# A change to a kernel

A Trainium2 kernel in raw Bass. Each change is traced through the code before it is run; then its result is given, and at the end why.

## The inputs

From the reference program:

~~~python
D_MODEL = 1024
BATCH = 1
SEQ = 256
DEPTH = 1
GRID_W = 64
CTX_LEN = 256
MIX_W = D_MODEL
F_GROUPS = 4
F_DIM = D_MODEL // 8
FOURIER_W = F_GROUPS * F_DIM
GDN_HEADS = 4
GDN_DK = D_MODEL // 8
GDN_DV = D_MODEL // 8
QK_W = GDN_HEADS * GDN_DK
V_W = GDN_HEADS * GDN_DV
IN_W = FOURIER_W + 2 * QK_W + 2 * V_W + 4 * GDN_HEADS
SHORT_CONV = 3
CHUNK = 64
D_FF = ((8 * D_MODEL // 3 + 127) // 128) * 128
EPS = 1e-6
DEPTH_2 = 2
N_MIXERS = 2
N_LAYERS_A = (DEPTH_2 + 1) // 2
N_LAYERS_B = DEPTH_2 // 2
PLE_DIM = 256
CONV_A_WIDTH = 3
D_RNN = D_MODEL
LRU_BLOCK = 256
N_LRU_BLOCKS = D_RNN // LRU_BLOCK
CONV_B_WIDTH = 4
RG_C = 8.0
N_GROUPS = 4
EXPERTS_PER_GROUP = 8
N_EXPERTS = N_GROUPS * EXPERTS_PER_GROUP
TOP_K = 2
D_EXPERT = 512
ROUTE_BLOCK = 128
_drawn_inputs = setup_inputs
def setup_inputs(seed=0):
    out = dict(first_inputs(seed))
    for name, value in second_inputs(seed + 1).items():
        if name != "x":
            out[name + "_2"] = value
    return out
def setup_inputs(seed=0):
    import zlib
    import numpy as np
    out = dict(_drawn_inputs(seed))
    spreads = {}
    factors = {'b_rgate_b_2': 59.177,
     'b_igate_b_2': 31.412,
     'b_router_group_2': 5.198,
     'b_router_expert_2': 4.119,
     'norm_ple_2': 3.757,
     'b_ple_gate_2': 31.043}
    for name, (base, spread) in spreads.items():
        noise = np.random.default_rng([zlib.crc32(name.encode()), seed]).standard_normal(out[name].shape)
        drawn = base * np.exp(spread * noise) if base else spread * noise
        out[name] = __import__('jax').numpy.asarray(drawn.astype(out[name].dtype))
    for name, factor in factors.items():
        out[name] = (out[name] * factor).astype(out[name].dtype)
    return out
~~~

## The kernel

This version passes the check below. Parts that the changes do not touch are left out, as marked.

~~~python
import math
import numpy as np
import concourse.bass as bass
from concourse import mybir
F32 = mybir.dt.float32
F32R = mybir.dt.float32r
I32 = mybir.dt.int32
U32 = mybir.dt.uint32
ALU = mybir.AluOpType
ACT = mybir.ActivationFunctionType
AX = mybir.AxisListType.X
P = 128
D = 1024
KT = D // P
SEQ = 256
NH = SEQ // P
# ... lines 17 to 21 left out
EPS = 1e-6
RG_C = 8.0
# ... lines 24 to 38 stand in the diff
    f"{n}_and_others" for n in ("natural_log_exp", "silu", "sigmoid", "gelu_apprx_tanh", "exp", "sqrt"))
BANKS = 4
LOG1P = [1.0 / (2 * i + 1) for i in range(8)]
def layout(items):
    at, out = 0, {}
# ... lines 44 to 47 left out
PARAMS, PARAMS_N = layout([
    ("c", 16), ("b_ada", 48), ("g_pre_mix", 8), ("g_post_mix", 8), ("g_pre_ffn", 8), ("g_post_ffn", 8),
# ... lines 50 to 56 stand in the diff
])
MASKS, MASKS_N = layout([("neg", 2 * P)])
# ... lines 59 to 72 left out
def expert_loads(place):
    return len(range(place, EXPERT_CHUNKS, EXPERT_SLOTS))
def place_of(q):
    quad, at = divmod(q, 3 * TOGETHER)
    return quad, *divmod(at, TOGETHER)
def in_parts(quad, kind):
    return quad == QUADS - 1 if kind == 2 else quad == 0
def consumed_by(layer, q):
    quad, kind, y = place_of(q)
    n = layer * QUADS + quad + 1
    if kind == 2:
        return "down_mm", 2 * n
    if in_parts(quad, kind) and y < TOGETHER - 1:
        return "part_mm", (2 * layer + kind) * (TOGETHER - 1) + y + 1
    return ("gate_mm", "up_mm")[kind], n
def plan():
    first, n, use, at = {}, 0, {}, 0
# ... lines 90 to 99 left out
    for c, last in enumerate((4, 8, 10, 12, 14)):
# ... lines 101 to 112 left out
    for layer in range(2):
# ... lines 114 to 121 left out
    loads, until, turn = [0] * RING, {}, 0
# ... lines 123 to 125 left out
    for name, count, _ in DENSE:
        moe = name.startswith("moe")
        for c in range(RING if moe else count):
# ... lines 129 to 138 left out
                r, turn = (LOAD_SLOTS - 1, 0)[c], 1
            else:
                r, turn = turn % LOAD_SLOTS, turn + 1
            until[r] = held_until.get((n, r), until.get(r))
            slot[n], arrival[n], load_after[n] = r, 16 * (loads[r] + 1), until.get(r)
            loads[r] += expert_loads(EXPERT_RINGS.index(r)) if moe else 1
            until[r] = free[n]
            if name in SPLIT and n not in whole:
                r = LOAD_SLOTS + len(splits) % 2
                high_slot[n], high_after[n] = r, held_until.get((n, r), until.get(r))
                until[r] = free[n]
# ... lines 150 to 171 left out
SEMAPHORES = [
# ... lines 173 to 177 left out
    "gate_cols", "gc_exp", "kk_mm", "g_rows", "b_rows", "g_diff", "g_masked", "decay", "qd_exp", "att_exp",
    "at_ready", "qk_mm", "att_ready", "solved", "tt_zero", "diag_act", "diag_pool", "scaled_v", "qd_ready",
# ... lines 180 to 186 stand in the diff
    "part_mm", "down_half", "w_high", "w_low", "w_low_dve", "x_high", "prod_ready", "y_ready", "cat_gated", "lru_mul",
] + [f"slot_full{r}" for r in range(RING)] + ["odd_full0", "odd_full1", "spare_full", "halves_full"] + [f"dense_free{b}" for b in range(BANKS)] \
  + [f"ov_{what}{layer}" for layer in range(2) for what in ("full", "gu", "sg", "hh", "t", "ht", "down", "add")]
def build(nc, t):
    S = {name: nc.alloc_semaphore(name) for name in SEMAPHORES}
# ... lines 192 to 194 left out
        at = nc.sbuf_base - 4 * int(np.prod(shape[1:]))
        rounded[tensor.name] = nc.alloc_sbuf_tensor_at(f"{name}_rounded", shape, F32R, offset=at)
        return tensor
    def rv(ap):
        return bass.AP(rounded[ap.tensor.name], ap.offset, ap.ap)
    ring = [both_ways(f"ring{r}", [P, CHUNK]) for r in range(RING)]
    bank = [nc.alloc_psum_tensor(f"bank{b}", [P, 512], F32) for b in range(8)]
    hT = nc.alloc_sbuf_tensor("hT", [P, KT, SEQ], F32)
    xn = both_ways("xn", [P, KT, 2, SEQ])
    params = both_ways("params", [P, PARAMS_N])
# ... lines 205 to 208 left out
    spare = both_ways("spare", [P, CHUNK])
    flag = nc.alloc_sbuf_tensor("flag", [P, 1], I32)
    def par(name, a=0, size=None):
        at, n = PARAMS[name]
        return params[:, at + a:at + (n if size is None else a + size)]
    def con(name):
        at, n = CONSTS[name]
        return consts[:, at:at + n]
    def wk(name, size=None, off=0):
        at, n = WORK[name]
        return work[:, at + off:at + off + (size or n)]
    def flat(at, n):
        assert at + n <= WORK_N
        return work[:, at:at + n]
    ident, ones, strict = con("ident"), con("ones"), con("strict")
# ... lines 224 to 288 left out
    y_low = [sq1[:, 2 * x:2 * x + 2] for x in range(2)]
    weighed, slot_w = flat(5632, 256), flat(7600, 1)
# ... lines 291 to 298 stand in the diff
    rstd_tok = flat(7340, 2)
    rstd_sb = flat(19552, SEQ)
    def rt(at, n):
        return flat(6728 + at, NH * n).rearrange("p (u c) -> p u c", u=NH)
# ... lines 303 to 306 left out
    def ple_y(layer, b):
        if b == 0:
            return flat(6400, 2 * 1208).rearrange("p (k t) -> p k t", k=2)[:, :, 0:SEQ]
        return pT[:, layer] if b == 1 else sq1[:, 2 * b:2 * b + 2]
# ... lines 311 to 315 left out
    th, gi = ([flat(8192 + 1024 * (2 * i + d), 6144).rearrange("p (f k t) -> p f k t", f=6, k=4)[:, 0:5:4] for d in range(2)]
# ... lines 317 to 325 left out
    yh = flat(4096, 2048).rearrange("p (k t) -> p k t", k=KT)
    xh = sq1
# ... lines 328 to 334 stand in the diff
    def expert_arrived(eng, layer, q):
        place = q % EXPERT_SLOTS
        r = EXPERT_RINGS[place]
        if r is None:
            before = layer * sum(transfers(x) for x in range(place, EXPERT_CHUNKS, EXPERT_SLOTS))
        else:
            before = ARRIVAL[FIRST[f"moe{layer}"] + r] // 16 - 1
        eng.wait_ge(S[expert_slots[place][1]], 16 * (before + sum(transfers(x) for x in range(place, q + 1, EXPERT_SLOTS))))
    def expert_columns(q, at, n):
        parts = expert_slots[q % EXPERT_SLOTS][0]
        size = CHUNK // len(parts)
        return parts[at // size][:, at % size:at % size + n]
    def arrived(eng, n, half=1):
        if n in HALVED and half == 0:
            eng.wait_ge(S["half_full"], 16 * (HALVED.index(n) + 1))
# ... lines 350 to 360 left out
    def _(sp):
        def load(n, src, size):
            if LOAD_AFTER[n]:
                sem, value = LOAD_AFTER[n]
                sp.wait_ge(S[sem], value)
            sp.dma_start(ring[SLOT[n]][:, 0:size], src).then_inc(S[f"slot_full{SLOT[n]}"], 16)
        sp.dma_start(ctxT, t["ctx"]).then_inc(S["token_load"], 16)
        sp.dma_start(hT[:], t["x"]).then_inc(S["token_load"], 16)
        seen = 0
        for name, count, size in DENSE:
            base = FIRST[name]
            if not name.startswith("moe"):
                if name == "w_out_b":
                    up = t["w_up"][1].rearrange("e (p j) f -> e p (j f)", j=KT)
                    sp.wait_ge(S["dense_full"], USE["in_b"] + 2)
                    sp.dma_start(spare[:].rearrange("p (e c) -> p e c", e=TOGETHER),
                                 up[0:TOGETHER][:, :, 0:CHUNK // 4].rearrange("e p c -> p e c")).then_inc(S["spare_full"], 16)
# ... lines 378 to 385 left out
            def expert(q, only=None):
                quad, kind, y = place_of(q)
                parts, full = expert_slots[q % EXPERT_SLOTS]
                first, size = quad * TOGETHER, CHUNK // len(parts)
                if (quad, kind) == (QUADS - 1, 2) and y > 1:
                    columns = weights[kind][first:first + TOGETHER].rearrange("e p (j n) -> e p j n", j=4)[:, :, 2:4, 512 * (y - 2):512 * (y - 1)]
                    for e in range(TOGETHER):
                        sp.dma_start(expert_columns(q, CHUNK // 4 * e, CHUNK // 4).rearrange("p (j n) -> p j n", j=2), columns[e])\
                            .then_inc(S[full], 16)
                    return
                for x, out in enumerate(parts):
                    if only not in (None, x):
                        continue
                    if in_parts(quad, kind):
                        n = TOGETHER // len(parts)
                        columns = slice(CHUNK // 4 * y, CHUNK // 4 * y + CHUNK // 4)
                        sp.dma_start(out.rearrange("p (e c) -> p e c", e=n),
                                     weights[kind][first + n * x:first + n * x + n][:, :, columns].rearrange("e p c -> p e c")).then_inc(S[full], 16)
                    else:
                        sp.dma_start(out, weights[kind][first + y][:, size * x:size * x + size]).then_inc(S[full], 16)
            def load_embedding():
                sp.wait_ge(*((S["h_ready"], KT), (S["dense_full"], USE["out_b"]))[layer])
                sp.dma_start(ple_w, t["dense"][N_DENSE + layer][:, 0:2 * D]).then_inc(S["ple_w_load"], 16)
            def released_slots(places):
                for p in places:
                    name, value = LOAD_AFTER[base + EXPERT_RINGS[p]]
                    sp.wait_ge(S[name], value)
                    expert(p)
            if layer == 0:
                load_embedding()
# ... lines 416 to 435 stand in the diff
                    sp.wait_ge(S["route_ready"], layer + 1)
                    over = sp.value_load(flag[0:1, 0:1], min_val=0, max_val=1)
                    with sp.If(over > 0):
                        with sp.Fori(0, E) as e:
                            sp.wait_ge(S[f"ov_down{layer}"], e * 4 + 1)
                            for r, w in ((1, gate), (3, up)):
                                sp.dma_start(ring[r][:], w[e]).then_inc(S[f"ov_full{layer}"], 16)
# ... lines 443 to 448 stand in the diff
            n = FIRST[f"ple{layer}"]
            sp.wait_ge(S[LOAD_AFTER[n][0]], LOAD_AFTER[n][1])
            for (a, b), full in zip(parts_of(n), ("half_full", f"slot_full{SLOT[n]}")):
                sp.dma_start(ring[SLOT[n]][:, a:b], t["dense"][seen][:, a:b]).then_inc(S[full], 16)
        for half in range(2):
            part = slice(4 * half, 4 * half + 4)
            sp.wait_ge(S["fin_ready"], half + 1)
            sp.dma_start(t["out"][:, part], yT[:, part]).then_inc(S["out_store"], 16)
        sp.wait_ge(S["out_store"], 32)
    @block.tensor
    def _(pe):
        mm = nc.tensor.matmul
        count = {}
        def signal(ins, name):
            ins.then_inc(S[name], 1)
            count[name] = count.get(name, 0) + 1
            return count[name]
# ... lines 466 to 482 left out
        def dense_split(use, tiles, x, ready=None, n_k=KT, width=512):
# ... lines 484 to 521 left out
        def projection(stage, chunk, uses, x, ready, ahead=None, between=None, step=None, together=0):
            def tiles(b):
                return USE[stage] + b, [(FIRST[chunk] + b // 2, (2 * b + i) % 4) for i in range(2)]
# ... lines 525 to 529 left out
        def sum_squares(tiles=range(KT), squared=sq1):
# ... lines 531 to 698 left out
        for s in range(2):
            for pair in range(2):
                pe.wait_ge(S[("p5_act", "p5_dve")[pair]], s + 1)
# ... lines 702 to 731 left out
        def key_weights(n):
            for d in range(2):
                e, u = 2 * n + d, token_of(n, d)
                pe.wait_ge(S["egk_ready"], EGK_ORDER.index(e) + 1)
# ... lines 736 to 789 left out
        xs = [xnT[:, k] for k in range(KT)]
# ... lines 791 to 794 left out
        def norm_input(tiles=range(KT), squared=sq1):
# ... lines 796 to 809 left out
        w_r = par("w_router").rearrange("p (l k c) -> p l k c", l=2, k=KT)
        def token_sums(tiles):
            for k in tiles:
                if k % 2 == 0:
                    pe.wait_ge(S["sq_ready"], 4 * (count["norms"] + 1) + k // 2 + 1)
                for u in range(NH):
                    last = mm(bank[5][:, u:u + 1], sq1[:, k, P * u:P * u + P], ones[:, 0:1], start=k == u == 0,
                              stop=k == KT - 1 and u == 1)
            if tiles[-1] == KT - 1:
                signal(last, "ss_ready")
                count["norms"] += 1
# ... lines 821 to 827 stand in the diff
        def routing_ahead(layer):
            token_sums(early)
            router(layer, early)
# ... lines 831 to 840 stand in the diff
                released(pe, moe.last_use[layer] - 3 + m)
                for i in range(4):
                    last = nc.tensor.transpose(bank[m][:, P * i:P * i + P],
# ... lines 844 to 872 stand in the diff
                    out = bank[2 + k // 4][:, P * (k % 4):P * (k % 4) + P]
                    for u in range(NH):
                        last = mm(out, xtok[:, u, k], rv(oneh[:, u].rearrange("p x s -> p (x s)")).bitcast(F32),
                                  start=u == 0, stop=u == NH - 1)
                return last
            def gather(i):
                pe.wait_ge(S["onehot"], done + i + 1)
                gathered().then_inc(S["gather_mm"], 1)
            def overflow(over):
                with pe.If(over > 0):
# ... lines 883 to 906 left out
                    pe.wait_ge(S[f"ov_add{layer}"], 6 * E + 1)
                    gathered().then_inc(S[f"ov_gu{layer}"], 1)
                    pe.wait_ge(S[f"ov_add{layer}"], 6 * E + 2)
                    nc.tensor.nop()
            def scatter(i, parts=range(4)):
                pe.wait_ge(S["y_low"], done + layer + i + 1)
                pe.wait_ge(S["chosen"], done + i + 1)
                for q in parts:
# ... lines 915 to 922 left out
                    for x in range(2):
                        at = P * (2 * q + x) % 512
                        rest = y_low[q // 2][:, at // SEQ, at % SEQ:at % SEQ + P]
                        mm(b[:, SEQ * x:SEQ * x + SEQ], rv(y_high[q // 2][:, at:at + P]), rv(chosen), start=True, stop=False)
                        last = mm(b[:, SEQ * x:SEQ * x + SEQ], rv(rest), rv(chosen), start=False, stop=True)
# ... lines 928 to 935 stand in the diff
                return slice(SLOTS * y, SLOTS * y + SLOTS)
            def up_or_gate(i, kind, out, sem):
                first, parts = (3 * i + kind) * TOGETHER, in_parts(i, kind)
                for k in range(KT):
                    if parts and k % 2 == 0:
# ... lines 941 to 950 left out
            def down(i, half, j):
                first, parts = (3 * i + 2) * TOGETHER, in_parts(i, 2)
# ... lines 953 to 967 left out
            for i in range(QUADS):
                pe.wait_ge(S["xg_act"], done + i + 1)
                pe.wait_ge(S["xg_dve"], done + i + 1)
                if i == QUADS - 1:
# ... lines 972 to 977 stand in the diff
                    gather(i + 1)
                if i:
# ... lines 980 to 986 stand in the diff
                if i:
# ... lines 988 to 990 left out
                for u in range(NH):
# ... lines 992 to 1039 left out
        moe.last_use = [USE["out_a"] + 3, USE["out_b"] + 3]
# ... lines 1041 to 1090 left out
    def bc(ap, shape):
        for _ in range(len(shape) - len(ap.shape)):
            ap = ap.unsqueeze(len(ap.shape))
        return ap.to_broadcast(shape)
    @block.scalar
    def _(act):
        count = {}
        def signal(ins, name):
            ins.then_inc(S[name], 1)
            count[name] = count.get(name, 0) + 1
            return count[name]
        def after(ins):
            act.wait_ge(S["act_step"], signal(ins, "act_step"))
        def free(ins, use):
            ins.then_inc(S[f"dense_free{use % BANKS}"], 1)
        def full(use):
            act.wait_ge(S["dense_full"], use + 1)
# ... lines 1108 to 1112 left out
        def squares(src, waits, out=sq1, sums=bank[4][:, 0:SEQ], rstd=bank[5][:, 0:SEQ]):
            functions(LN_EXP)
            for i, (sem, value) in enumerate(waits):
# ... lines 1116 to 1135 left out
        def scaled_input(at=None, out=xh):
# ... lines 1137 to 1155 left out
        act.dma_start(params[:], t["params"]).then_inc(S["param_load"], 16)
# ... lines 1157 to 1165 left out
        for i in range(4):
            pair = slice(2 * i, 2 * i + 2)
# ... lines 1168 to 1201 left out
        signal(act.activation(gtmp[1], gtmp[1], ACT.Exp, scale=-1.0), "ab_act")
# ... lines 1203 to 1334 left out
        for i in range(4):
# ... lines 1336 to 1338 left out
            pair = slice(2 * i, 2 * i + 2)
# ... lines 1340 to 1344 left out
        act.activation(rstd_sq, rstd_sb, ACT.Exp, scale=-1.0)
        signal(act.activation(rstd_sb, rstd_sb, ACT.Exp, scale=-0.5), "rstd_ready")
# ... lines 1347 to 1358 left out
        released(act, USE["in_a"] + 11)
        high(yh[:, 6:8], yT[:, 6:8])
# ... lines 1361 to 1395 stand in the diff
                if i == QUADS - 1:
                    with act.If(over > 0):
                        with act.Fori(0, E) as e:
                            for u in range(NH):
                                act.wait_ge(S[f"ov_gu{layer}"], e * 4 + (u * 2 + 2))
                                act.activation(sg, bank[0][:], ACT.Silu).then_inc(S[f"ov_sg{layer}"], 1)
                                act.wait_ge(S[f"ov_t{layer}"], e * 2 + u + 1)
                                act.activation(hidT, bank[4][:], ACT.Copy).then_inc(S[f"ov_ht{layer}"], 1)
# ... lines 1404 to 1409 stand in the diff
                    act.wait_ge(S["gather_mm"], done + i + 2)
                    act.activation(xg[:, 0:4], bank[2][:], ACT.Copy).then_inc(S["xg_act"], 1)
                act.wait_ge(S["t_mm"], done + i + 1)
                act.activation(hidT, bank[4][:], ACT.Copy).then_inc(S["ht_sb"], 1)
                act.wait_ge(S["pwt_mm"], done + i + 1)
                act.activation(weighed, bank[4][:, 0:SEQ], ACT.Identity, accum_out=slot_w).then_inc(S["slot_w"], 1)
                act.wait_ge(S["slot_w"], done + i + 1)
                for half in range(2):
                    act.wait_ge(S["down_mm"], 2 * (done + i) + half + 1)
                    act.activation(rv(y_high[half]), bank[6 + half][:], ACT.Identity, scale=slot_w).then_inc(S["y_high"], 1)
# ... lines 1420 to 1425 left out
        def ple(layer):
# ... lines 1427 to 1432 left out
            for b in range(4):
# ... lines 1434 to 1438 left out
                pair = slice(2 * b, 2 * b + 2)
# ... lines 1440 to 1456 left out
        signal(act.activation(nlt[1], nlt[1], ACT.Exp, scale=-1.0), "lru_exp")
# ... lines 1458 to 1469 left out
        for half in range(2):
# ... lines 1471 to 1491 left out
            for b in range(2):
                pair = slice(4 * half + 2 * b, 4 * half + 2 * b + 2)
# ... lines 1494 to 1502 left out
    def _(pool):
        pool.memset(wk("S", KT * 32), 0.0).then_inc(S["zeroed"], 1)
        n_split = [0]
        def split_low(chunks):
            for _ in range(chunks):
                n = SPLITS[n_split[0]]
                for i, (a, b) in enumerate(parts_of(n)):
# ... lines 1510 to 1513 left out
                    pool.tensor_tensor(rv(w), w, rv(high_store[HIGH_SLOT[n]][:, a:b]), ALU.subtract).then_inc(S["w_low"], 1)
# ... lines 1515 to 1523 left out
        for e in range(8):
# ... lines 1525 to 1529 left out
            pool.tensor_tensor(x, x, heads(neg[:, 0]), (ALU.add, ALU.subtract)[d]).then_inc(S["g_masked"], 1)
# ... lines 1531 to 1559 left out
        for e in range(6):
            d, u = e % 2, token_of(e // 2, e % 2)
            pool.tensor_tensor(kd[:, e], ktok[:, u], bc(kdc[:, d, u], shape), ALU.mult).then_inc(S["kd_ready"], 1)
        for e in EGK_ORDER:
            d, u = e % 2, token_of(e // 2, e % 2)
            pool.tensor_tensor(egk[d][:, u], ktok[:, u], bc(begc[:, d, u], shape), ALU.mult).then_inc(S["egk_ready"], 1)
# ... lines 1566 to 1571 stand in the diff
                    pool.wait_ge(S["pwt_mm"], done + i)
                for u in range(NH):
                    last = pool.tensor_tensor(onehw[:, u], rv(oneh[:, u]),
                                              bc(wgt[:, u, TOGETHER * i:TOGETHER * i + TOGETHER], [P, TOGETHER, SLOTS]), ALU.mult)
# ... lines 1576 to 1578 left out
    def _(dve):
        v = nc.vector
        count = {}
        def signal(ins, name):
            ins.then_inc(S[name], 1)
            count[name] = count.get(name, 0) + 1
            return count[name]
        def after(ins):
            dve.wait_ge(S["dve_step"], signal(ins, "dve_step"))
        def free(ins, use):
            ins.then_inc(S[f"dense_free{use % BANKS}"], 1)
        def full(use):
            dve.wait_ge(S["dense_full"], use + 1)
            return bank[use % BANKS]
# ... lines 1593 to 1601 left out
        def weights_low(n, halves=(0, 1)):
            for half in halves:
# ... lines 1604 to 1608 left out
                v.tensor_tensor(rv(w), w, rv(high_store[HIGH_SLOT[n]][:, a:b]), ALU.subtract).then_inc(S["w_low_dve"], 1)
# ... lines 1610 to 1898 left out
        for j in range(KT):
# ... lines 1900 to 1906 left out
            if j % 2:
                n = USE["in_a"] + 3 * (j // 2) + 2
                x = full(n)
                pair = slice((j - 1) % 4, (j - 1) % 4 + 2)
# ... lines 1911 to 1920 left out
        def add_output(stage, layer):
            for b in range(4):
                n = USE[stage] + b
                x = full(n)
                pair = slice(2 * b, 2 * b + 2)
                free(v.tensor_tensor(hT[:, pair], hT[:, pair], x[:].rearrange("p (k t) -> p k t", k=2), ALU.add), n)
                released(dve, n)
                for k in (2 * b, 2 * b + 1):
                    signal(v.tensor_scalar(xnT[:, k], hT[:, k], par("norm_ffn", 8 * layer + k, 1), None, ALU.mult), "xn_ready")
# ... lines 1930 to 1982 stand in the diff
            after(v.tensor_tensor(rt(196, 1), rt(194, 1), rt(62, 1), ALU.mult))
            after(v.tensor_tensor(rt(198, 1), rt(196, 1), rt(190, 1), ALU.mult))
# ... lines 1985 to 2001 stand in the diff
            def take():
                gathered(4).then_inc(S["xg_dve"], 1)
            def overflow(over):
                with dve.If(over > 0):
                    dve.wait_ge(S["onehot_w"], done + QUADS)
                    dve.wait_ge(S["xg_act"], done + QUADS)
                    v.memset(rt(604, 1), 0.0).then_inc(S[f"ov_down{layer}"], 1)
                    with dve.Fori(0, E) as e:
                        dve.wait_ge(S[f"ov_full{layer}"], e * 48 + 48)
                        for u in range(NH):
                            v.memset(rv(oneh[:, 1 - u]).bitcast(F32), 0.0)
                            v.tensor_copy(rv(oneh[:, u]), ident.rearrange("p (x s) -> p x s", x=TOGETHER)).then_inc(S[f"ov_add{layer}"], 1)
# ... lines 2014 to 2028 left out
                    dve.wait_ge(S[f"ov_add{layer}"], 6 * E)
                    select(QUADS - 1, f"ov_add{layer}")
                    dve.wait_ge(S[f"ov_gu{layer}"], 4 * E + 1)
# ... lines 2032 to 2034 left out
            def add(i, parts=range(4)):
                if done + i:
                    dve.wait_ge(S["scat_add"], 4 * (done + i))
                for q in parts:
                    dve.wait_ge(S["scat_mm"], 4 * (done + i) + q + 1)
                    pair = slice(2 * q, 2 * q + 2)
# ... lines 2041 to 2044 left out
            dve.wait_ge(S["route_ready"], layer + 1)
            over = dve.value_load(flag[0:1, 0:1], min_val=0, max_val=1)
            for i in range(QUADS):
# ... lines 2048 to 2063 left out
                v.tensor_scalar(rv(chosen), weighed, 0.0, None, ALU.is_gt).then_inc(S["chosen"], 1)
# ... lines 2065 to 2073 left out
        def ple(layer):
# ... lines 2075 to 2085 left out
            for b in range(4):
                n = USE[f"ple{layer}"] + b
                x = full(n)
                pair = slice(2 * b, 2 * b + 2)
                g = gsb[:, pair]
                free(v.tensor_tensor(g, x[:].rearrange("p (k t) -> p k t", k=2), rstd_sb.unsqueeze(1).to_broadcast([P, 2, SEQ]), ALU.mult), n)
                dve.wait_ge(S["gate_ready"], 8 * layer + b + 1)
# ... lines 2093 to 2145 left out
        def scans(j):
# ... lines 2147 to 2151 left out
            dve.wait_ge(S["gate_ready"], 4 + j // 2 + 1)
# ... lines 2153 to 2184 left out
def tiles(w):
    k, n = w.shape
    return np.ascontiguousarray(w.reshape(k // P, P, n).transpose(1, 0, 2))
def columns(v):
    v = v.reshape(-1, P)
    return np.ascontiguousarray(v.T)
def constants():
# ... lines 2192 to 2195 left out
    parts = {
# ... lines 2197 to 2210 left out
def kernel(**inputs):
# ... lines 2212 to 2215 left out
    each = lambda v: np.broadcast_to(v.reshape(1, -1), (P, v.size))
    w_in, conv = a["w_in"][0], a["w_qkv_conv"][0]
    both = np.stack([a["c"][0], a["c_ctx"]], 1)
    parts = {
        "c": tiles(both), "b_ada": columns(a["b_ada"]), "g_pre_mix": columns(a["g_pre_mix"]),
        "g_post_mix": columns(a["g_post_mix"]), "g_pre_ffn": columns(a["g_pre_ffn"]),
        "g_post_ffn": columns(a["g_post_ffn"]), "w_ab": tiles(w_in[:, 2560:]),
        "conv": conv.reshape(3, 12, P).transpose(2, 1, 0), "a_log": each(a["a_log"]), "dt_bias": each(a["dt_bias"]),
        "g_gdn": columns(a["g_gdn"]), "w_dwc": a["w_dwc"].reshape(9, FT, P).transpose(2, 1, 0),
        "norm_mix": columns(a["norm_mix_2"]), "conv_a": a["conv_a_2"].reshape(3, KT, P).transpose(2, 1, 0),
        "conv_b": a["conv_b_2"].reshape(4, KT, P).transpose(2, 1, 0), "conv_bias": columns(a["conv_bias_b_2"]),
# ... lines 2227 to 2237 stand in the diff
        return [tiles(w[:, n:n + width]).reshape(P, -1) for n in range(0, w.shape[1], width)]
    def tile_order(w, order):
        return np.concatenate([w[:, P * i:P * i + P] for i in order], 1)
# ... lines 2241 to 2269 left out
~~~

## The check

Each version is built for the chip and then run in the instruction-level simulator with its race detector on. The run must end, and the outputs must be finite and agree with the reference within bounds. A version can fail by a data race, a semaphore race, a deadlock, NaN or inf, wrong values, a read of memory that it has not written, or a refusal by the build. The simulator fills memory that was never written with NaN and refuses most reads of bytes that still belong to an earlier tile.

## Change 1, to the kernel above

~~~diff
--- before.py
+++ after.py
@@ -24,15 +24,17 @@
 N_GROUPS = 4
 PER_GROUP = 8
 E = N_GROUPS * PER_GROUP
+LOGITS = 8 + E
 DE = 512
 SLOTS = 32
 TOGETHER = P // SLOTS
 QUADS = E // TOGETHER
 EXPERT_CHUNKS = 3 * E
+EMBEDS = 5
 RING = 6
 LOAD_SLOTS = 4
 EXPERT_SLOTS = 10
-EXPERT_RINGS = (0, 1, None, None, None, None, 2, 4, 3, 5)
+EXPERT_RINGS = (0, 1, None, None, None, 5, 2, 4, 3, None)
 CHUNK = 4096
 NEG = -1e30
 LN_EXP, SILU, SIGMOID, GELU, EXP, SQRT = (
@@ -50,7 +52,7 @@
     ("w_ab", KT * 16), ("conv", 12 * 3), ("a_log", 8), ("dt_bias", 8), ("g_gdn", 1), ("w_dwc", FT * 9),
     ("norm_mix", 16), ("conv_a", 8 * 3), ("conv_b", 8 * 4), ("conv_bias", 8), ("b_rg", 16), ("b_ig", 16),
     ("lam", 16), ("norm_ffn", 16), ("norm_ple", 16), ("b_ple", 16), ("norm_final", 8),
-    ("w_router", 2 * KT * 36), ("b_router", 2 * 36),
+    ("w_router", 2 * KT * LOGITS), ("b_router", 2 * LOGITS),
 ])
 CONSTS, CONSTS_N = layout([
     ("ident", P), ("upper", P), ("lower", P), ("strict", P), ("ones", P), ("sel", P), ("iota", SLOTS), ("iota1", SLOTS), ("eps", 1),
@@ -180,7 +182,7 @@
     "kd_ready", "egk_ready", "p5_mm", "p5_act", "p5_dve", "p5x_mm", "p5x_act", "p5x_dve", "p6_mm", "p6_act", "p6_dve",
     "p6x_mm", "tt_act", "tt_dve", "w_mm", "w_sb", "vn_mm", "vn_sb", "o_mm", "ds_mm", "s_ready",
     "o_sq", "o_ss", "o_rstd", "cat_ready", "conv_ready", "ffn_silu", "c_sb",
-    "tok_mm", "tok_sb", "gate_ready", "mask_ready", "lg_mm", "lg_sb", "lg_cols", "route_dve", "route_act", "rank_mm", "route_ready",
+    "tok_mm", "tok_sb", "gate_ready", "mask_ready", "lg_mm", "route_dve", "route_act", "rank_mm", "route_ready",
     "onehot", "onehot_w", "gather_mm", "xg_act", "xg_dve", "gate_mm", "up_mm", "sg_sb", "hh_sb", "t_mm", "ht_sb",
     "down_mm", "y_high", "y_low", "pwt_mm", "chosen", "slot_w", "scat_mm", "scat_add",
     "ple_w_load", "half_full", "ple_mm", "ple_sb", "emb_ready", "lru_log", "lru_r", "lru_exp", "lru_var", "lru_sqrt", "fin_ready",
@@ -291,8 +293,7 @@
     chosen = flat(7344, 256)
     oneh = flat(5888, 256).rearrange("p (u x s) -> p u x s", u=NH, x=TOGETHER)
     onehw = flat(6144, 256).rearrange("p (u x s) -> p u x s", u=NH, x=TOGETHER)
-    lgT = flat(6400, 256)
-    lg = flat(6656, 72).rearrange("p (u c) -> p u c", u=NH)
+    lg = flat(6656, NH * LOGITS).rearrange("p (u c) -> p u c", u=NH)
     rankm = flat(7928, NH * E).rearrange("p (u e) -> p u e", u=NH)
     wgt = flat(7996, NH * E).rearrange("p (u e) -> p u e", u=NH)
     wov = flat(8064, NH * E).rearrange("p (u e) -> p u e", u=NH)
@@ -328,7 +329,7 @@
     ov_y = [flat(8192 + 512 * x, 512) for x in range(2)]
     odd = [flat(8192 + CHUNK * x, CHUNK) for x in range(2)]
     halves = [xnT.rearrange("p k t -> p (k t)"), ple_w]
-    others = {2: ([odd[0]], "odd_full0"), 3: ([odd[1]], "odd_full1"), 4: ([spare[:]], "spare_full"), 5: (halves, "halves_full")}
+    others = {2: ([odd[0]], "odd_full0"), 3: ([odd[1]], "odd_full1"), 4: ([spare[:]], "spare_full"), 9: (halves, "halves_full")}
     expert_slots = [([ring[r][:]], f"slot_full{r}") if r is not None else others[p] for p, r in enumerate(EXPERT_RINGS)]
     def transfers(q):
         return TOGETHER if q >= EXPERT_CHUNKS - 2 else len(expert_slots[q % EXPERT_SLOTS][0])
@@ -416,20 +417,18 @@
                 sp.wait_ge(S["h_ready"], 2 * KT)
                 for q in (2, 3, 4):
                     expert(q)
-                released_slots((0, 1, 6, 7, 8, 9))
+                released_slots((0, 1, 6, 7, 8, 5))
             else:
                 released_slots((0, 1))
                 load_embedding()
-                released_slots((8, 9))
+                released_slots((8, 5))
                 sp.wait_ge(S["lru_mul"], 4)
                 expert(2)
                 sp.wait_ge(S["lru_mul"], KT)
                 expert(3)
                 released_slots((6, 7))
             sp.wait_ge(S["tok_mm"], 4 * (layer + 1))
-            expert(5, 0)
-            sp.wait_ge(S["ple_mm"], 4 * (layer + 1))
-            expert(5, 1)
+            expert(9, 0)
             by_tile = t["w_down"][layer].rearrange("e (j p) f -> e p j f", p=P)
             for q in range(EXPERT_SLOTS, EXPERT_CHUNKS):
                 if place_of(q) == (QUADS - 1, 0, 0):
@@ -443,6 +442,9 @@
                             sp.dma_start(ring[5][:].rearrange("p (j f) -> p j f", j=4), by_tile[e]).then_inc(S[f"ov_full{layer}"], 16)
                         sp.wait_ge(S[f"ov_down{layer}"], 4 * E + 1)
                         sp.nop()
+                if q == EXPERT_SLOTS + TOGETHER:
+                    sp.wait_ge(S["ple_mm"], EMBEDS * (layer + 1))
+                    expert(9, 1)
                 name, value = consumed_by(layer, q - EXPERT_SLOTS)
                 sp.wait_ge(S[name], value)
                 expert(q)
@@ -821,7 +823,9 @@
         def router(layer, tiles):
             for k in tiles:
                 pe.wait_ge(S["xn_ready"], KT * n_normed[0] + k + 1)
-                last = mm(bank[7][0:36, 0:SEQ], w_r[:, layer, k], xs[k], start=k == 0, stop=k == KT - 1)
+                for u in range(NH):
+                    last = mm(bank[6][:, LOGITS * u:LOGITS * u + LOGITS], xs[k][:, P * u:P * u + P], w_r[:, layer, k],
+                              start=k == u == 0, stop=k == KT - 1 and u == 1)
             if tiles[-1] == KT - 1:
                 signal(last, "lg_mm")
                 n_normed[0] += 1
@@ -831,10 +835,10 @@
         projection("out_a", "w_out_a", 4, [[x[:, k] for k in range(KT)] for x in (yh, yT)], ("y_ready", 1),
                    lambda: routing_ahead(0))
         def moe(layer):
-            def embedded(b, n):
-                for i in range(2):
+            def embedded(n, *columns):
+                for i, j in enumerate(columns):
                     for k in range(2):
-                        at = D * k + P * (2 * b + i)
+                        at = D * k + P * j
                         last = mm(bank[n][:, SEQ * i:SEQ * i + SEQ], ple_w[:, at:at + P], pT[:, layer, k], start=k == 0, stop=k == 1)
                 signal(last, "ple_mm")
             def tokens(m):
@@ -844,29 +848,20 @@
                                                xnT[:, 4 * (m % 2) + i, P * (m // 2):P * (m // 2) + P], ident)
                 signal(last, "tok_mm")
             router(layer, (4, 5))
-            tokens(0)
             token_sums(late)
             router(layer, (6, 7))
-            tokens(1)
-            pe.wait_ge(S["lg_sb"], layer + 1)
-            for u in range(NH):
-                last = nc.tensor.transpose(bank[6][:, 36 * u:36 * u + 36], lgT[0:36, P * u:P * u + P], ident[0:36, 0:36])
-            signal(last, "lg_cols")
-            tokens(2)
-            tokens(3)
+            for m in range(4):
+                tokens(m)
             pe.wait_ge(S["mask_load"], 32)
             pe.wait_ge(S["ple_w_load"], 16 * (layer + 1))
-            embedded(2, 4)
-            embedded(0, 7)
+            embedded(4, 4)
             pe.wait_ge(S["mask_ready"], layer + 1)
             m0, m1 = rt(240, E)[:, 0], rt(240, E)[:, 1]
             mm(bank[5][:, 0:E], strict, m0, start=True, stop=True)
             mm(bank[5][:, E:2 * E], ones, m0, start=True, stop=False)
-            mm(bank[5][:, E:2 * E], strict, m1, start=False, stop=True)
-            mm(bank[5][:, 2 * E:3 * E], ones, m0, start=True, stop=False)
-            signal(mm(bank[5][:, 2 * E:3 * E], ones, m1, start=False, stop=True), "rank_mm")
-            pe.wait_ge(S["tok_sb"], 4 * layer + 1)
-            embedded(3, 0)
+            signal(mm(bank[5][:, E:2 * E], strict, m1, start=False, stop=True), "rank_mm")
+            mm(bank[7][:, 0:E], ones, m0, start=True, stop=False)
+            signal(mm(bank[7][:, 0:E], ones, m1, start=False, stop=True), "rank_mm")
             done = layer * QUADS
             def gathered():
                 for k in range(KT):
@@ -928,8 +923,7 @@
                     last.then_inc(S["scat_mm"], 1)
             pe.wait_ge(S["tok_sb"], 4 * (layer + 1))
             gather(0)
-            embedded(1, 6)
-            pe.wait_ge(S["ple_sb"], 4 * layer + 3)
+            embedded(6, 5)
             pe.wait_ge(S["route_ready"], layer + 1)
             over = pe.value_load(flag[0:1, 0:1], min_val=0, max_val=1)
             def slots(y):
@@ -972,6 +966,11 @@
                     overflow(over)
                 up_or_gate(i, 0, bank[0], "gate_mm")
                 up_or_gate(i, 1, bank[1], "up_mm")
+                if i == 0:
+                    pe.wait_ge(S["ple_sb"], EMBEDS * layer + 2)
+                    embedded(7, 0, 1)
+                    embedded(4, 6, 7)
+                    embedded(6, 2, 3)
                 if i < QUADS - 1:
                     if i > 1:
                         pe.wait_ge(S["scat_add"], 4 * (done + i - 1))
@@ -980,7 +979,7 @@
                     pe.wait_ge(S["chosen"], done + i)
                 pe.wait_ge(S["hh_sb"], done + i + 1)
                 if i == 0:
-                    pe.wait_ge(S["ple_sb"], 4 * layer + 4)
+                    pe.wait_ge(S["ple_sb"], EMBEDS * (layer + 1))
                 for j in range(4):
                     ins = nc.tensor.transpose(bank[4][:, P * j:P * j + P], hh[:, j:DE:4], ident)
                 ins.then_inc(S["t_mm"], 1)
@@ -1361,35 +1360,29 @@
         split_next()
         def moe(layer):
             squares(hT, uses_free(USE[("out_a", "out_b")[layer]]), sums=bank[5][:, 0:NH], rstd=rstd_tok)
-            def embedded(b, n):
-                act.wait_ge(S["ple_mm"], 4 * layer + (2, 0, 3, 1).index(b) + 1)
-                signal(act.activation(ple_y(layer, b), bank[n][:].rearrange("p (k t) -> p k t", k=2), ACT.Copy), "ple_sb")
-            act.wait_ge(S["lg_mm"], layer + 1)
-            signal(act.activation(lgT[0:36, :], bank[7][0:36, 0:SEQ], ACT.Copy), "lg_sb")
+            def embedded(nth, n, *columns):
+                act.wait_ge(S["ple_mm"], EMBEDS * layer + nth)
+                a, e = columns[0], columns[-1] + 1
+                signal(act.activation(ple_y(layer, a // 2)[:, a % 2:a % 2 + e - a],
+                                      bank[n][:, 0:SEQ * (e - a)].rearrange("p (k t) -> p k t", k=e - a), ACT.Copy), "ple_sb")
             act.wait_ge(S["rstd_ready"], count["rstd_ready"])
             def tokens(m):
                 act.wait_ge(S["tok_mm"], 4 * layer + m + 1)
                 x = bank[m][:].rearrange("p (f k) -> p k f", k=KT)
                 part = (slice(None), m // 2, slice(None), slice(64 * (m % 2), 64 * (m % 2) + 64))
                 signal(act.activation(xtok[part], x, ACT.Identity, scale=rstd_tok[:, m // 2:m // 2 + 1]), "tok_sb")
-            tokens(0)
-            act.wait_ge(S["route_dve"], 2 * layer + 1)
+            for m in range(4):
+                tokens(m)
+            act.wait_ge(S["route_dve"], layer + 1)
             for u in range(NH):
-                last = act.activation(rt(52, 4)[:, u], lg[:, u, 0:4], ACT.Exp, bias=rt(50, 1)[:, u], accum_out=rt(60, 1)[:, u])
-            signal(last, "route_act")
-            tokens(1)
-            tokens(2)
-            act.wait_ge(S["route_dve"], 2 * layer + 2)
+                act.activation(rt(52, 4)[:, u], lg[:, u, 0:4], ACT.Exp, bias=rt(50, 1)[:, u], accum_out=rt(60, 1)[:, u])
             signal(act.activation(rt(190, 1), rt(188, 1), ACT.Exp), "route_act")
-            tokens(3)
-            embedded(2, 4)
-            embedded(0, 7)
-            embedded(3, 0)
+            embedded(1, 4, 4)
             done = layer * QUADS
             functions(SILU)
             act.wait_ge(S["gather_mm"], done + 1)
             act.activation(xg[:, 0:4], bank[2][:], ACT.Copy).then_inc(S["xg_act"], 1)
-            embedded(1, 6)
+            embedded(2, 6, 5)
             act.wait_ge(S["route_ready"], layer + 1)
             over = act.value_load(flag[0:1, 0:1], min_val=0, max_val=1)
             for i in range(QUADS):
@@ -1404,6 +1397,10 @@
                         act.nop()
                 act.wait_ge(S["gate_mm"], done + i + 1)
                 act.activation(sg, bank[0][:], ACT.Silu).then_inc(S["sg_sb"], 1)
+                if i == 0:
+                    embedded(3, 7, 0, 1)
+                    embedded(4, 4, 6, 7)
+                    embedded(5, 6, 2, 3)
                 if i == QUADS - 1:
                     functions(LN_EXP)
                 if i < QUADS - 1:
@@ -1566,6 +1563,7 @@
         split_low(2 + 11 + 8 + 6 + 2)
         for layer in range(2):
             done = layer * QUADS
+            pool.wait_ge(S["route_ready"], layer + 1)
             for i in range(QUADS):
                 pool.wait_ge(S["onehot"], done + i + 1)
                 if done + i:
@@ -1930,53 +1928,53 @@
         add_output("out_a", 0)
         def moe(layer):
             done = layer * QUADS
-            after(v.memset(rt(0, 8), -3e38))
             iota, iota1 = con("iota"), con("iota1")
             roots()
-            dve.wait_ge(S["lg_cols"], layer + 1)
-            g8, gm, gi, oneg, let, les, em, ei = (rt(a, n) for a, n in (
-                (0, 8), (16, 8), (32, 8), (64, 4), (72, 32), (136, 8), (152, 8), (168, 8)))
-            bias = par("b_router", 36 * layer, 36)
+            dve.wait_ge(S["lg_mm"], layer + 1)
+            gm, gi, other, les, em, ei = (rt(a, n) for a, n in ((16, 8), (32, 8), (72, E), (432, E), (152, 8), (168, 8)))
+            bias = par("b_router", LOGITS * layer, LOGITS)
             for u in range(NH):
-                v.scalar_tensor_tensor(g8[:, u, 0:N_GROUPS], bank[6][:, 36 * u:36 * u + N_GROUPS], rstd_tok[:, u:u + 1],
-                                       bias[:, 0:N_GROUPS], ALU.mult, ALU.add)
-            for u in range(NH):
-                last = v.scalar_tensor_tensor(lg[:, u], bank[6][:, 36 * u:36 * u + 36], rstd_tok[:, u:u + 1], bias,
+                last = v.scalar_tensor_tensor(lg[:, u], bank[6][:, LOGITS * u:LOGITS * u + LOGITS], rstd_tok[:, u:u + 1], bias,
                                               ALU.mult, ALU.add)
             after(last)
             for u in range(NH):
-                last = v.max(gm[:, u], g8[:, u])
+                last = v.max(gm[:, u], lg[:, u, 0:8])
             after(last)
-            signal(v.tensor_scalar(rt(50, 1), gm[:, :, 0:1], -1.0, None, ALU.mult), "route_dve")
             for u in range(NH):
-                last = v.max_index(gi[:, u].bitcast(U32), gm[:, u], g8[:, u])
+                last = v.max_index(gi[:, u].bitcast(U32), gm[:, u], lg[:, u, 0:8])
             after(last)
-            first_group = gi.bitcast(U32)[:, :, 0:1]
-            after(v.tensor_tensor(oneg, iota[:, 0:N_GROUPS].unsqueeze(1).to_broadcast([P, NH, N_GROUPS]),
-                                  first_group.to_broadcast([P, NH, N_GROUPS]), ALU.is_equal))
-            for u in range(NH):
-                last = v.tensor_tensor(let[:, u].rearrange("p (e g) -> p e g", g=N_GROUPS),
-                                       lg[:, u, N_GROUPS:].rearrange("p (g e) -> p e g", g=N_GROUPS),
-                                       oneg[:, u].unsqueeze(1).to_broadcast([P, PER_GROUP, N_GROUPS]), ALU.mult)
-            after(last)
-            after(v.reduce_sum(les, let.rearrange("p u (e g) -> p u e g", g=N_GROUPS), axis=AX))
+            by_group = [P, NH, N_GROUPS, PER_GROUP]
+            after(v.tensor_tensor(other.rearrange("p u (g e) -> p u g e", g=N_GROUPS),
+                                  iota[:, 0:N_GROUPS].unsqueeze(1).unsqueeze(3).to_broadcast(by_group),
+                                  gi.bitcast(U32)[:, :, 0:1].unsqueeze(3).to_broadcast(by_group), ALU.not_equal))
+            after(v.scalar_tensor_tensor(les, other, NEG, lg[:, :, 8:], ALU.mult, ALU.add))
             for u in range(NH):
                 last = v.max(em[:, u], les[:, u])
             after(last)
-            signal(v.tensor_tensor(rt(188, 1), em[:, :, 1:2], em[:, :, 0:1], ALU.subtract), "route_dve")
             for u in range(NH):
                 last = v.max_index(ei[:, u].bitcast(U32), em[:, u], les[:, u])
             after(last)
-            picked = rt(200, 2)
-            after(v.scalar_tensor_tensor(picked, first_group.to_broadcast([P, NH, 2]), float(PER_GROUP),
-                                         ei.bitcast(U32)[:, :, 0:2], ALU.mult, ALU.add))
             m1, m2, m12 = rt(304, E), rt(368, E), rt(240, E)
-            for i, m in enumerate((m1, m2)):
-                last = v.tensor_tensor(m, iota[:, 0:E].unsqueeze(1).to_broadcast([P, NH, E]),
-                                       picked[:, :, i:i + 1].to_broadcast([P, NH, E]), ALU.is_equal)
-            after(last)
+            pair = [P, 2, NH, E]
+            after(v.tensor_tensor(flat(6728 + 304, 2 * NH * E).rearrange("p (i u e) -> p i u e", i=2, u=NH),
+                                  iota.unsqueeze(1).unsqueeze(1).to_broadcast(pair),
+                                  ei.bitcast(U32)[:, :, 0:2].rearrange("p u i -> p i u").unsqueeze(3).to_broadcast(pair), ALU.is_equal))
             signal(v.tensor_tensor(m12, m1, m2, ALU.add), "mask_ready")
-            dve.wait_ge(S["route_act"], 2 * layer + 2)
+            v.tensor_scalar(rt(50, 1), gm[:, :, 0:1], -1.0, None, ALU.mult)
+            signal(v.tensor_tensor(rt(188, 1), em[:, :, 1:2], em[:, :, 0:1], ALU.subtract), "route_dve")
+            dve.wait_ge(S["mask_ready"], layer + 1)
+            dve.wait_ge(S["rank_mm"], 2 * layer + 1)
+            ranks = bank[5][:, 0:2 * E].rearrange("p (u e) -> p u e", u=NH)
+            after(v.scalar_tensor_tensor(rankm, ranks, 1.0, m12, ALU.add, ALU.mult))
+            def select(i, name="onehot"):
+                for u in range(NH):
+                    last = v.tensor_tensor(rv(oneh[:, u]), iota1.unsqueeze(1).to_broadcast([P, TOGETHER, SLOTS]),
+                                           bc(rankm[:, u, TOGETHER * i:TOGETHER * i + TOGETHER], [P, TOGETHER, SLOTS]), ALU.is_equal)
+                last.then_inc(S[name], 1)
+            select(0)
+            dve.wait_ge(S["rank_mm"], 2 * layer + 2)
+            after(v.reduce_max(rt(496, 1)[:, 0], bank[7][:, 0:E], axis=AX))
+            dve.wait_ge(S["route_act"], layer + 1)
             v.reciprocal(rt(62, 1), rt(60, 1))
             after(v.tensor_scalar(rt(192, 1), rt(190, 1), 1.0, None, ALU.add))
             after(v.reciprocal(rt(194, 1), rt(192, 1)))
@@ -1985,17 +1983,7 @@
             v.tensor_tensor(m1, m1, rt(196, 1).to_broadcast([P, NH, E]), ALU.mult)
             after(v.tensor_tensor(m2, m2, rt(198, 1).to_broadcast([P, NH, E]), ALU.mult))
             after(v.tensor_tensor(wgt, m1, m2, ALU.add))
-            dve.wait_ge(S["rank_mm"], layer + 1)
-            ranks = bank[5][:, 0:2 * E].rearrange("p (u e) -> p u e", u=NH)
-            after(v.scalar_tensor_tensor(rankm, ranks, 1.0, m12, ALU.add, ALU.mult))
-            def select(i, name="onehot"):
-                for u in range(NH):
-                    last = v.tensor_tensor(rv(oneh[:, u]), iota1.unsqueeze(1).to_broadcast([P, TOGETHER, SLOTS]),
-                                           bc(rankm[:, u, TOGETHER * i:TOGETHER * i + TOGETHER], [P, TOGETHER, SLOTS]), ALU.is_equal)
-                last.then_inc(S[name], 1)
-            select(0)
-            after(v.reduce_max(rt(496, 1)[:, 0], bank[5][:, 2 * E:3 * E], axis=AX))
-            after(v.scalar_tensor_tensor(wov, rankm, float(SLOTS + 1), wgt, ALU.is_ge, ALU.mult))
+            v.scalar_tensor_tensor(wov, rankm, float(SLOTS + 1), wgt, ALU.is_ge, ALU.mult)
             signal(v.tensor_scalar(flag[:], rt(496, 1)[:, 0], float(SLOTS), None, ALU.is_gt), "route_ready")
             def gathered(k):
                 return v.tensor_copy(xg[:, k:k + 4], bank[2 + k // 4][:].rearrange("p (k s) -> p k s", k=4))
@@ -2227,11 +2215,11 @@
         "b_rg": columns(a["b_rgate_b_2"]), "b_ig": columns(a["b_igate_b_2"]), "lam": columns(a["lam_b_2"]),
         "norm_ffn": columns(a["norm_ffn_2"]), "norm_ple": columns(a["norm_ple_2"]), "b_ple": columns(a["b_ple_gate_2"]),
         "norm_final": columns(a["norm_final_2"]),
-        "w_router": np.stack([tiles(np.concatenate([a["w_router_group_2"][l], a["w_router_expert_2"][l]], 1))
+        "w_router": np.stack([tiles(np.concatenate([a["w_router_group_2"][l], np.zeros((D, 8 - N_GROUPS)), a["w_router_expert_2"][l]], 1))
                               for l in range(2)], 1),
-        "b_router": each(np.concatenate([a["b_router_group_2"], a["b_router_expert_2"]], 1)),
+        "b_router": each(np.concatenate([a["b_router_group_2"], np.full((2, 8 - N_GROUPS), NEG), a["b_router_expert_2"]], 1)),
     }
-    params = np.concatenate([parts[n].reshape(P, -1) for n in PARAMS], 1)
+    params = np.concatenate([parts[n].reshape(P, -1) for n in PARAMS], 1).astype(np.float32)
     assert params.shape == (P, PARAMS_N) and consts.shape == (P, CONSTS_N) and masks.shape == (P, MASKS_N)
     dft["w_f"] = a["w_fourier"][0].transpose(1, 0, 2).reshape(P, -1)
     def chunks(w, width=512):
~~~

### Trace

1. Hunks in order.
   - Constants: `LOGITS` = 40, `EMBEDS` = 5. `EXPERT_RINGS` now gives ring 5 to place 5 and None to place 9.
   - `PARAMS` widths go from 36 to 40. Semaphores `lg_sb` and `lg_cols` are dropped.
   - `lgT` goes; `lg` becomes 80 columns at 6656.
   - `others`: the `halves` pair (`xnT`, `ple_w`, `halves_full`) moves from place 5 to place 9.
   - SP: `released_slots` lists 5 instead of 9; `expert(9, 0)` follows `tok_mm`, and `expert(9, 1)` comes at q = 14.
   - PE: the router writes bank 6 as tokens by logits. Ranks go to bank 5, totals to bank 7, `rank_mm` twice a layer. Embeddings become five groups in banks 4, 6, 7, 4, 6.
   - ACT: five `embedded`, one `route_dve` wait, one `route_act`.
   - Pool: a `route_ready` wait.
   - DVE: routing rewritten, `select(0)` moved ahead of the weights.
   - Host: padded router weights and bias, cast to float32.

2. Router. `mm(bank[6][:, LOGITS * u:...], xs[k][:, P * u:P * u + P], w_r[:, layer, k], start=k == u == 0, ...)` has K = 128, M = 128, N = 40. Does u = 1 at k = 0 accumulate on stale data? The start at u = 0 clears the bank's bits, and the Trainium skill's PSUM page says a later matmul overwrites where the bit is clear. Columns 40–79 therefore overwrite once, then add. Bank 6 is next written by `embedded(6, 5)`, after PE's wait on `mask_ready`, which DVE signals after `after(last)` on the reads of bank 6.

3. Removed waits. `lg_sb` and `lg_cols` guarded the transpose through `lgT`, now gone; DVE waits on `lg_mm` instead. `tok_sb` 4·layer+1 guarded bank 0 for `embedded(3, 0)`, which no longer writes bank 0.

4. Work columns. `lg` covers 6656–6735; `gm` starts at 6744, `gi` at 6760, `other` 6800–6863, `m12` 6968–7031, the pair view 7032–7159 (`m1` then `m2`), `les` 7160–7223, `rt(496,1)` 7224–7225. Live names do not meet. `ple_y` b = 0 takes 6400–6655 and 7608–7863, below `rankm` at 7928.

5. Values. `other` is 1 outside the chosen group, so `les` is about −1e30 there and the exact logit inside (0·NEG + lg). Eight entries remain in the group, so `v.max` ranks those and `max_index` gives the global expert index directly. Padding logits are 0·rstd − 1e30, never first, and `ACT.Exp` reads only `lg[:, u, 0:4]`. Finite and equivalent.

6. Route semaphores. Layer 0: `route_dve` 1, `route_act` 1, `rank_mm` 1 then 2; layer 1: 2, 2, 3 then 4, against waits `layer + 1`, `2 * layer + 1` and `2 * layer + 2`. `select(0)` now precedes `wgt`; would Pool read `wgt` early? `pool.wait_ge(S["route_ready"], layer + 1)` follows the `wgt` write and its `after`.

7. Bank 7. The totals are read by `reduce_max`, whose `after` precedes the `flag` write and `route_ready`. PE waits on `route_ready` before `embedded(7, 0, 1)`. Ordered.

8. Embeddings. ACT's first two raise `ple_sb` to 5·layer+2 before its loop; PE waits for that, then refills banks 7, 4 and 6. Columns 2, 3 go to `pT[:, layer]` last, after `ple_mm` 5·layer+5, so no matmul reads `pT` after the overwrite. Could SP hang at q = 14? Its wait for `ple_mm` needs PE through q = 0–7, all loaded before the loop; q = 10–13 are released by the gate matmuls. PE's down of quad 0 needs q = 8–11, and the second half of 9 follows `ple_mm`, which PE has by then issued. No cycle.

9. Place 5's count. Which chunks use it? q = 5, 15, ..., 95: ten chunks. For q = 95, `place_of` gives 95 = 7·12 + 11, hence quad 7, kind 2, y = 3. `expert` takes the branch `(quad, kind) == (QUADS - 1, 2) and y > 1` and issues one DMA per e, four in all, each `.then_inc(S[full], 16)`. `full` is now `slot_full5`. Per layer that semaphore rises by 16·(9 + 4) = 208.

10. The planned base. For a ring place, `before = ARRIVAL[FIRST[f"moe{layer}"] + r] // 16 - 1`, and `arrival[n]` is `16 * (loads[r] + 1)`, with `loads[r] += expert_loads(EXPERT_RINGS.index(r))`. `expert_loads(5)` is `len(range(5, 96, 10))` = 10, not 13. Does another line make up the three? `transfers(q)` counts 4 for q ≥ 94, but for a ring place only in the sum added to `before`; the None branch takes `layer` times the place's whole sum of `transfers` as `before`, the ring branch does not. Before the change the places of q = 94 and 95 (4 and 5) were both None, and ring 5 sat at place 9, whose nine chunks carry one transfer each. The dense loads in the printed lines take `LOAD_SLOTS` rings 0–3, so ring 5's load count comes only from the experts; the overflow load into `ring[5]` raises `ov_full` instead.

11. Layer 0 by hand, base 0: q = 5 waits 16, q = 15 waits 32, q = 95 waits 16·13 = 208. All true. Layer 1, base 10: q = 5 waits 16·11 = 176, q = 15 waits 192, q = 25 waits 208. `slot_full5` already stands at 208 from layer 0. All three pass with no layer 1 load landed; q = 35 waits 224, met by q = 5's load alone.

12. Does something else order PE's read of q = 15 after its load? SP issues that load after `consumed_by(1, 5)`, a PE signal; this protects the old contents but says nothing of arrival. The only arrival wait shown is `expert_arrived`. Same-queue DMAs give no help here: before that read PE waits for no load issued after q = 15's, and the DMA page asks for the full completion count. So the write of `ring[5]` and PE's matmul read of it are unordered from layer 1's first use on.

13. Weighing. The routing, embedding and bank moves close. The deficit of three transfers on `slot_full5` is certain on every schedule, since it is arithmetic on fixed counts. The forecast is that layer 1's up and gate matmuls read `ring[5]` with no ordering against the DMA that fills it, which a race detector should report before any output comparison; wrong values would be the later symptom.

Verdict before the run: it fails with a data race (chance of passing: 4 in 100).

### Result

The version failed with a data race.

~~~text
RaceCondition: Single-core race (core 0)
READ(ring5) without proper synchronization with prior op WRITE(ring5) that updates slot_full5 to 256, but this READ only waited on slot_full5 >= 240. The prior op is SDMA packets on HWDGE queue of SP (qSPDynamicHW) engines 0,1,2,3,4,5,6,7,8,9,10,11,12,13,14,15 (#189 on engine 0).
Prior Instruction I-453 :  SP DMACopy wait:S[part_mm]>=11 out=[dt.float32@ring5_set:[[4096, 128], [1, 4096]]] in=[dt.float32@in_w_gate_set+20447232:[[4096, 128], [1, 4096]]] queue=qSPDynamicHW mode=Copy oob_is_err=True cce_op=AluOpType.bypass single_packet=False ant_dge_precooked=True  update:S[slot_full5]+=16
Current Instruction I-7454 :  PE Matmult wait:S[slot_full5]>=208 out=[dt.float32@bank0_set+49152:[[512, 32], [1, 512]]] in=[dt.float32@ring5_set:[[4096, 128], [1, 512]], dt.float32@work_set+2144:[[19808, 128], [1, 32]]] start_tensor_calc=True stop_tensor_calc=False tile_size=(128, 32) tile_position=(0, 96) 
~~~

## Trying a fix

Step 10 found it. I-453 loads layer 1's q = 15, raising `slot_full5` to 256; I-7454's own wait is 208, three transfers (48) low. Both exceed step 11's 240 and 192 by 16, likely one earlier load. `expert_loads` must count the final chunk's four transfers.

~~~diff
--- before.py
+++ after.py
@@ -74,5 +74,5 @@
     return use[f"ada{part}"] + i if i < first else use[f"ada{part}b"] + i - first
 def expert_loads(place):
-    return len(range(place, EXPERT_CHUNKS, EXPERT_SLOTS))
+    return sum(TOGETHER if q >= EXPERT_CHUNKS - 2 else 1 for q in range(place, EXPERT_CHUNKS, EXPERT_SLOTS))
 def place_of(q):
     quad, at = divmod(q, 3 * TOGETHER)
~~~

`expert_loads(5)` becomes 9 + 4 = 13, so layer 1's waits rise by 48 and q = 15 waits for 256, the value I-453 supplies. The other ring places stay at 10 or 9, because q = 94 uses the spare. A count too high would deadlock, but thirteen matches the DMAs issued. The remaining risk is a fault late in layer 1, after the read that stopped this run, or an unseen use of `expert_loads`. Chance of passing: 90 in 100.

The patched version deadlocked.

~~~text
DeadlockException: Deadlock detected!
simulate(): machine quiescent with 39 timeline(s) still parked — deadlock:
  core 0 I-10387: parked on SemWait { wait: SyncWait { sync_type: semaphore, id: 181, ant_name: Some("route_ready"), wait_mode: sem_ge_imm, wait_value: Some(2), wait_reg: None }, receive_overhead_ns: 8 }
  core 0 I-12106: parked on SemWait { wait: SyncWait { sync_type: semaphore, id: 175, ant_name: Some("gate_ready"), wait_mode: sem_ge_imm, wait_value: Some(3), wait_reg: None }, receive_overhead_ns: 7 }
  core 0 I-12108: parked on DeviceAcquire { device: Engine { engine: DVE, component: WAIT_STAGE }, role: OTHER, parts: DeviceParts { mask: 65535, mode: 0 } }
  core 0 I-12110: parked on DeviceAcquire { device: Engine { engine: DVE, component: WAIT_STAGE }, role: OTHER, parts: DeviceParts { mask: 65535, mode: 0 } }
[cut]
~~~

### A second try, on top of the first

The first try's arithmetic was right, but its patch likely fell short: the race is not reported, and a new deadlock stops layer 0. In the printed waits `gate_ready` 3 is `ple(0)` at b = 2, so DVE waits there for ACT; the `route_ready` 2 wait is for layer 1. The message is cut before any blocker. The patch changed all that `expert_loads` returns, and a left-out line likely uses it as a chunk count to find a place's last chunk. With 13, place 5 ends at 5 + 10·12 = 125 instead of 95; `consumed_by(0, 125)` gives `up_mm` 11, which layer 0 cannot reach with eight quads. A release of ring 5 likely waits on that. Repair: restore the chunk count and count transfers separately, only for `loads`.

~~~diff
--- before.py
+++ after.py
@@ -74,4 +74,6 @@
     return use[f"ada{part}"] + i if i < first else use[f"ada{part}b"] + i - first
 def expert_loads(place):
+    return len(range(place, EXPERT_CHUNKS, EXPERT_SLOTS))
+def expert_transfers(place):
     return sum(TOGETHER if q >= EXPERT_CHUNKS - 2 else 1 for q in range(place, EXPERT_CHUNKS, EXPERT_SLOTS))
 def place_of(q):
@@ -144,5 +146,5 @@
             until[r] = held_until.get((n, r), until.get(r))
             slot[n], arrival[n], load_after[n] = r, 16 * (loads[r] + 1), until.get(r)
-            loads[r] += expert_loads(EXPERT_RINGS.index(r)) if moe else 1
+            loads[r] += expert_transfers(EXPERT_RINGS.index(r)) if moe else 1
             until[r] = free[n]
             if name in SPLIT and n not in whole:
~~~

Layer 1 still waits for 240 and 256 on `slot_full5`, because `loads` takes 13 transfers. Any left-out use of `expert_loads` again sees 10 chunks, so place 5 ends at q = 95 and its release is `down_mm` 16 in layer 0, which PE reaches. The left-out use is inferred, not read. A fault late in layer 1, beyond the first run's stop, remains possible. Chance of passing: 88 in 100.

The patched version passed the check.

The pass confirms that the plan of ring 5 now agrees with its DMAs and cures the fault; nothing of change 1 is given up. The two tries differ only in who receives 13, so a left-out caller of `expert_loads` exists; what it computes, the 125 included, stays a guess. "Changed all that `expert_loads` returns" is false: only places 4 and 5 changed. "Step 11's 240" follows from step 11's counts but is not printed there. The patched version was not run on a chip.

## Why change 1 failed

The deciding rule comes from the message and the DMA page: a read that nothing else orders after the load needs the full completion count. Before the change, ring 5 sat at place 9, where chunks and transfers were equal in number, and q = 95 fell to a None place, whose branch sums `transfers`. A chip could read stale weights too (not run).

The deadlock and the pass together add a rule: chunks and transfers are two counts once one chunk issues several DMAs. `loads` needs the transfers; whatever else calls `expert_loads` must keep getting the chunks.

The trace in hindsight. The forecast was right. Steps 9 and 10 decided it: 13 increments against 10 planned.

Step 10 is false in "ring 5's load count comes only from the experts". The matmul's 208 = 16·(11 + 2) gives a base of 11, so one load besides layer 0's ten is counted before layer 1's experts; it likely arises in left-out lines of `plan`.

Step 11 is therefore 16 low in layer 1: "176", "192", "208" are 192, 208, 224; q = 35 waits 240, not "224"; `slot_full5` "stands at 208" is 224. Its layer 0 values are 16 low too, with "base 0" 1 and q = 95 waiting 224, if that load comes before layer 0's experts, which the printed lines do not show. The deficit of three is unchanged.

Step 12's "first use on" is not borne out. PE reads q = 5 earlier, in quad 0's up matmuls, and no race is reported there. The message credits the read of q = 15 with 240, which is q = 5's load. The waits on `slot_full5` recounted above stay below 240 up to that read, so some other order supplied it; the printed lines do not show which.

To carry over. When a chunk that issues several DMAs moves to another slot, recount that slot's increments per layer and compare them with the base the next layer's waits start from; keep that count apart from the number of chunks.
